# A change to a kernel

A Trainium2 kernel in Tile for eight cores. Each change is traced through the code before it is run; then its result is given, and at the end why.

## The inputs

From the reference program:

~~~python
D_MODEL = 1024
BATCH = 1
SEQ = 512
DEPTH = 2
CTX_LEN = 256
GRID_W = 64
RMS_EPS = 1e-6
D_FF = 4 * D_MODEL
RW_HEADS = 8
RW_HEAD_DIM = 64
RW_WIDTH = RW_HEADS * RW_HEAD_DIM
RW_DECAY_RANK = 64
RW_ICLR_RANK = 64
RW_GATE_RANK = 128
RW_VRES_RANK = 32
RW_GN_EPS = 64e-5
RW_SPLIT = (RW_WIDTH, 2 * RW_WIDTH, 3 * RW_WIDTH,
            3 * RW_WIDTH + RW_DECAY_RANK,
            3 * RW_WIDTH + 2 * RW_DECAY_RANK,
            3 * RW_WIDTH + 2 * RW_DECAY_RANK + RW_ICLR_RANK,
            3 * RW_WIDTH + 2 * RW_DECAY_RANK + 2 * RW_ICLR_RANK)
RW_COLS = 3 * RW_WIDTH + 2 * RW_DECAY_RANK + 2 * RW_ICLR_RANK + RW_GATE_RANK
GLA_HEADS = 4
GLA_DK = 64
GLA_DV = 128
GLA_KW = GLA_HEADS * GLA_DK
GLA_VW = GLA_HEADS * GLA_DV
GLA_QKV_W = 2 * GLA_KW + GLA_VW
GLA_GATE_RANK = 16
GLA_TAU = 16.0
GLA_CHUNK = 64
GLA_SPLIT = (GLA_QKV_W, GLA_QKV_W + GLA_GATE_RANK, GLA_QKV_W + 2 * GLA_GATE_RANK)
GLA_COLS = GLA_QKV_W + 2 * GLA_GATE_RANK + GLA_VW
~~~

## The kernel

This version passes the check below. Parts that the changes do not touch are left out, as marked.

~~~python
import math
import concourse.bass as bass
import concourse.tile as tile
from concourse import mybir
BF = mybir.dt.bfloat16
F32 = mybir.dt.float32
AF = mybir.ActivationFunctionType
OP = mybir.AluOpType
GROUPS = [list(range(8))]
EIGHT = ("core_a", "core_b", "hbm")
DBG = None
def input_shard_spec():
# ... lines 13 to 38 left out
HALF = (slice(0, 64), slice(64, 128))
LAT = slice(0, 512)
CTX = slice(512, 768)
LO, CO = 2, 516
class Kern:
# ... lines 44 to 55 left out
    def p2(self):
        return self.pp.tile([128, 1024], F32, name="p2", tag="p2", bufs=2)
    def p1(self):
        return self.pp.tile([128, 512], F32, name="p1", tag="p1", bufs=4)
    def mm(self, out, lhsT, rhs, start=True, stop=True):
        return self.nc.tensor.matmul(out, lhsT, rhs, start=start, stop=stop)
    def warm(self, n, behind=None):
        ps = self.p1()
# ... lines 64 to 67 left out
    def act(self, out, in_, func=AF.Copy, **kw):
        i = self.nc.scalar.activation(out, in_, func, **kw)
        if func in (AF.Tanh, AF.Ln):
            assert (func == AF.Tanh) == (self.tset == 0)
            self.after(i, self.tload, False)
            self.tops.append(i)
        return i
    def after(self, a, b, sync=True):
        c = mybir.DependencyClass.Sync if sync else mybir.DependencyClass.NoSync
        self.tc.add_manual_dep(a.ins, b.ins.name, mybir.DependencyInfo(c, mybir.DependencyReason.DATA), reason="order")
    tsets = ("exp_and_others", "natural_log_exp_and_others")
    def table(self, t, behind=()):
        i = self.nc.scalar.preload_act_table_set(self.tsets[t])
        for p in list(self.tops) + list(behind):
            self.after(i, p, False)
        self.tset, self.tload, self.tops = t, i, []
# ... lines 84 to 88 left out
    def allgather(self, dst, src, pat):
        with self.tc.collective(replica_groups=GROUPS, shared_outs=[dst], sems=1) as cc:
            n = cc.remote_dma_broadcast_einops(dst, src, remote_sem=cc.sems[0], repeat=pat)
            cc.wait_inc(cc.sems[0], n, acquire=[dst])
    def alltoall(self, dst, src, pat):
        with self.tc.collective(replica_groups=GROUPS, shared_outs=[dst], sems=1) as cc:
            n = cc.remote_dma_broadcast_einops(dst, src, remote_sem=cc.sems[0], rearrange=pat)
            cc.wait_inc(cc.sems[0], n, acquire=[dst])
# ... lines 97 to 99 left out
        self.act(out, in_, AF.Ln, scale=scale, bias=b)
        self.tops.append(self.act(out, out, AF.Exp, scale=-0.5))
# ... lines 102 to 104 left out
    def consts(self):
# ... lines 106 to 112 left out
        self.idb = cp.tile([128, 128], BF, name="idb")
# ... lines 114 to 120 left out
    def consts_late(self):
# ... lines 122 to 142 left out
        self.selgq = cp.tile([128, 2, 64], BF, name="selgq")
        self.selgk = cp.tile([128, 2, 64], BF, name="selgk")
        nc.vector.tensor_scalar(out=self.selgq[:], in0=selr[:], scalar1=0.5 * 64 ** -0.5, scalar2=None, op0=OP.mult)
        nc.vector.tensor_scalar(out=self.selgk[:], in0=selk[:], scalar1=0.5, scalar2=None, op0=OP.mult)
        idv = cp.tile([128, 128], BF, name="idv")
        nc.vector.tensor_copy(out=idv[:], in_=ident[:])
        nc.vector.tensor_scalar(out=idv[64:128, :], in0=ident[64:128, :], scalar1=0.5, scalar2=None, op0=OP.mult)
        self.idv = idv
# ... lines 151 to 162 left out
        self.fb = []
# ... lines 164 to 169 left out
        inc = cp.tile([128, 64], BF, name="inc")
# ... lines 171 to 177 left out
        self.inc, self.stx = inc, stx
        self.incg = cp.tile([128, 64], BF, name="incg")
        self.after(nc.vector.tensor_scalar(out=self.incg[:], in0=inc[:], scalar1=1.0 / 16, scalar2=None, op0=OP.mult), self.scins, False)
# ... lines 181 to 196 left out
        dv = nc.vector
        mDT = cp.tile([128, 64], BF, name="mDT")
        mMG = cp.tile([128, 128], BF, name="mMG")
        self.after(dv.scalar_tensor_tensor(out=mDT[:], in0=stx[:], scalar=-1.0, in1=m16[:], op0=OP.mult, op1=OP.mult), self.scins, False)
        self.after(dv.tensor_copy(out=mMG[:, 0:64], in_=stx[:]), self.scins, False)
        self.after(dv.tensor_copy(out=mMG[:, 64:128], in_=inc[:]), self.scins, False)
# ... lines 203 to 205 left out
        self.after(dv.tensor_tensor(out=mD[:], in0=stt[:], in1=m16[:], op=OP.mult), self.scins, False)
        self.after(dv.tensor_tensor(out=mL2[:], in0=stt[:], in1=m32[:], op=OP.mult), self.scins, False)
        self.after(dv.tensor_tensor(out=mL1[:], in0=mL2[:], in1=mD[:], op=OP.subtract), self.scins, False)
        self.after(dv.tensor_tensor(out=mL2[:], in0=stt[:], in1=mL2[:], op=OP.subtract), self.scins, False)
        self.mDT, self.mMG, self.mD, self.mL1, self.mL2 = mDT, mMG, mD, mL1, mL2
    def vecs_a(self):
        nc, ins = self.nc, self.ins
        cc = self.cp.tile([16, 128], BF, name="cc")
# ... lines 214 to 223 left out
        self.cc, self.vra, self.xr = cc, vr, xr
    def silu_c(self):
        nc = self.nc
        ps = self.pp.tile([128, 2048], BF, name="pt", tag="p2", bufs=2)
# ... lines 228 to 230 left out
        th = self.cp.tile([128, 2, 8], F32, name="cth")
# ... lines 232 to 242 left out
    def vecs_b(self):
# ... lines 244 to 249 left out
        def dup(nm):
            src = ins[nm]
            src = src[:, 0, :] if len(src.shape) == 3 else src[:, :]
# ... lines 253 to 276 left out
    def layer_consts(self, l):
# ... lines 278 to 291 left out
        pv = self.sp.tile([128, 8], F32, name="pv", tag="pv", bufs=2)
# ... lines 293 to 295 left out
        self.pv = pv
# ... lines 297 to 303 left out
    def load_proj(self, l, gate):
# ... lines 305 to 307 left out
        t = self.wp.tile([128, 8, 896], BF, name="wproj")
        nc.gpsimd.memset(t[:, :, 784:832], 0.0)
        nc.gpsimd.memset(t[:, :, 848:896], 0.0)
        def ld(c0, n, col):
            src = w[l, :, bass.ds(col, n)] if not isinstance(col, int) else w[l, :, col:col + n]
# ... lines 313 to 324 left out
        self.wproj = t
    def load_gate(self, l, gate):
        nc, pid, w = self.nc, self.pid, self.ins["w_in"]
        t2 = self.wp.tile([128, 8, 320], BF, name="wgate")
# ... lines 329 to 332 left out
        self.wgate = t2
    def load_small(self, l):
# ... lines 335 to 350 left out
        if l == 1:
# ... lines 352 to 354 left out
            vu = self.wp.tile([32, 64], BF, name="wvu")
# ... lines 356 to 381 left out
        ps = self.p1()
# ... lines 383 to 407 left out
    def rstd(self, src, n, scale=1.0):
# ... lines 409 to 411 left out
        ps = self.p1()
# ... lines 413 to 417 left out
    def parts(self, n):
# ... lines 419 to 433 left out
    def residual(self, l, x, m, n, gain, scale=1.0):
# ... lines 435 to 445 left out
    def lowrank(self, h):
        ps = self.p1()
        p3 = ps[:].rearrange("p (j f) -> p j f", j=4)
# ... lines 449 to 453 left out
        stage = self.bp.tile([128, 8, 4, 96], BF, name="stage", tag="stage")
        self.allgather(stage[:], lr[:], "R p k f -> S p R k f")
        return stage
    def gather(self, h, n):
        ev = self.bp.tile([128, 8, 8, 96], BF, name="every", tag="every", bufs=2)
# ... lines 459 to 463 left out
    def proj(self, ev, w, c0, m, k_tiles=8, ctx=True):
        ps = self.p2()
# ... lines 466 to 471 left out
    def perm(self, ap, col):
        if col:
            return ap.rearrange("p (r w) -> p w r", w=64)
        return ap.rearrange("p (w r) -> p w r", r=8)
    def seqv(self, ap):
        return ap.rearrange("p (w r) -> p w r", r=8)
    def projmix(self, ev, c0, m, cols, fb, big=False):
        w = self.wproj
        if big:
            pl = self.p2()
            pc = pl[:, 512:1024]
        else:
            pl, pc = self.p1(), self.p1()
        for k in range(8):
            self.mm(pl[0:m, 0:512], w[:, k, c0:c0 + m], ev[:, :, k, 0:64], start=k == 0, stop=k == 7)
        for k in range(8):
            self.mm(pc[0:m, 0:256], w[:, k, c0:c0 + m], ev[:, :, k, 64:96], start=k == 0, stop=k == 7)
        for rows, col in cols:
            i = self.nc.vector.tensor_copy(out=self.seqv(fb[rows, LO:LO + 512]), in_=self.perm(pl[rows, 0:512], col))
            self.act(fb[rows, CO:CO + 256], pc[rows, 0:256])
        return i
    def mix(self, i, fb):
        ps = self.p2()
        for s, o in ((LAT, LO), (CTX, CO - 512)):
            for n, j in enumerate((1, 0, 2)):
                d = self.dg[:, i, 0 if (j == 2 and i < 4) else j, :]
                self.mm(ps[:, s], d, fb[:, s.start + o + j - 1:s.stop + o + j - 1], start=n == 0, stop=n == 2)
        return ps
# ... lines 500 to 503 left out
        return self.sp.tile(shape, dt, name=name, tag="i%d" % i)
    def mm768(self, ps, lhsT, rhs, m=128, po=0):
        for s in (LAT, CTX):
            self.mm(ps[po:po + m, s], lhsT, rhs[:, s])
    def quad(self, n, fn, chunks=range(12)):
        for c in chunks:
            for h in HALF:
                o, a, b = fn(h, c)
                self.mm(o, a, b)
    def logits(self, f, up, bias):
        ps = self.p2()
        for s in (LAT, CTX):
            w = (s.stop - s.start) // 64
            for h in HALF:
                self.mm(ps[h, s].rearrange("p (c n) -> p c n", n=64), self.e0[h, :],
                        self.us[h, bias, :].unsqueeze(1).broadcast_to([64, w, 64]), True, False)
            for c in range(s.start // 64, s.stop // 64):
                for h in HALF:
                    self.mm(ps[h, 64 * c:64 * c + 64], f[h, 64 * c:64 * c + 64], self.us[h, up, :], False, 64 * c + 64 == s.stop)
        return ps
    def cums(self, lw, mask):
        ps = self.p2()
        self.quad(64, lambda h, c: (ps[h, 64 * c:64 * c + 64], lw[h, c, :], mask[h, :]))
        return ps
# ... lines 528 to 535 stand in the diff
    def c3(self, ap):
        return ap.rearrange("p (c t) -> p c t", t=64)
    def layer(self, l, x, hown, ev, stage):
        nc, sp = self.nc, self.sp
        dv, po = nc.vector, nc.gpsimd
        rcol, gcol = (l == 1), (l == 0)
        full = slice(0, 128)
        A0, A1 = HALF
        n = 96 if l == 0 else 64
        pv = self.pv
        fb = self.fb
        def t768(name, tag=None, dt=BF):
            return sp.tile([128, 768], dt, name=name, tag=tag or name)
        def t12(name, tag=None, dt=BF):
            return sp.tile([128, 12, 64], dt, name=name, tag=tag or name)
        vv, f_wd, f_ad, f_rk = t768("vv"), t768("f_wd"), t768("f_ad"), t768("f_rk")
        f_gd, f_gqk, ald = t768("f_gd"), t768("f_gqk"), t768("ald")
        def silu(out, ps, rows):
            th = t768("th", dt=F32)
            self.act(th[rows, :], ps[rows, 0:768], AF.Tanh, scale=0.5)
            dv.scalar_tensor_tensor(out=out[rows, :], in0=th[rows, :], scalar=1.0, in1=ps[rows, 0:768], op0=OP.add, op1=OP.mult)
        def flip(dst, src, neg=False):
            ps = self.p2()
            self.quad(64, lambda h, c: (ps[h, 64 * c:64 * c + 64], src(h, c), self.idb[h, h]))
            self.act(dst, self.c3(ps[:, 0:768]), AF.Copy, scale=-1.0 if neg else 1.0)
# ... lines 561 to 568 left out
        def cat(t):
            return t[:].rearrange("p d c -> p (d c)")
        def sel(w, src):
            ps = self.p2()
            self.mm768(ps, w, src)
            return ps
        QR = sp.tile([128, 12, 2, 64], BF, name="QR")
        Kb, Bb = t12("Kb", "qs"), t12("Bb")
        kr, rd, rkp, kq, kk = t768("kr"), t768("rd"), t768("rkp"), t768("kq"), t768("kk")
        e1, e2, e3 = t768("e1"), t768("e2"), t768("e3")
        kf, ae, tha = t768("kf"), t768("ae"), t768("tha")
        lw = t12("lw")
        self.table(0)
        with self.tc.manual_schedule(engines={mybir.EngineType.PE, mybir.EngineType.Activation, mybir.EngineType.DVE}):
# ... lines 583 to 592 left out
            thw = t768("thw", dt=F32)
# ... lines 594 to 598 left out
            if l == 1:
                vtmp = t768("vtmp", "Bt")
                vf_ = sp.tile([64, 768], F32, name="vvf", tag="UW")
# ... lines 602 to 615 left out
            lam = self.lastv(ps, "lam")
            self.act(e2[:], ps[:, 0:768], AF.Exp)
            dv.tensor_tensor(out=ae[:], in0=ae[:], in1=e3[:], op=OP.mult)
            if l == 1:
# ... lines 620 to 622 left out
                vds = sp.tile([32, 768], BF, name="vds", tag="Kt")
                dv.tensor_copy(out=vds[:], in_=ps[0:32, 0:768])
            ps = sel(cat(self.selk), f_rk)
            dv.tensor_tensor(out=kr[:], in0=ps[:, 0:768], in1=kf[:], op=OP.mult)
            dv.tensor_tensor(out=Kb[:], in0=self.c3(kr[:]), in1=self.c3(e3[:]), op=OP.mult)
            self.table(1, [sqk])
            psq = sel(self.bdo[:], kq)
            kn = t768("kn", "GQ", F32)
            self.rsq(kn[:], psq[:, 0:768], 1.0, 1)
            ps = self.cums(lw, self.stx)
            self.act(e1[:], ps[:, 0:768], AF.Exp)
            ps = sel(cat(self.selr), f_rk)
            self.act(rd[:], ps[:, 0:768])
            dv.tensor_tensor(out=QR[:, :, 1, :], in0=self.c3(ps[:, 0:768]), in1=self.c3(e2[:]), op=OP.mult)
            pk = sel(cat(self.kks), f_rk)
            dv.tensor_tensor(out=kk[:], in0=pk[:, 0:768], in1=kn[:], op=OP.mult)
            dv.tensor_tensor(out=Bb[:], in0=self.c3(kk[:]), in1=self.c3(ae[:]), op=OP.mult)
            dv.tensor_tensor(out=QR[:, :, 0, :], in0=self.c3(kk[:]), in1=self.c3(e1[:]), op=OP.mult)
        if l == 0:
            self.load_gate(0, gate)
            self.vfirst = self.cp.tile([64, 768], BF, name="vfirst")
            po.tensor_copy(out=self.vfirst[:], in_=vv[A0, :])
            self.ada_load(1, gate)
        else:
            vda = self.bp.tile([32, 8, 768], BF, name="vda", tag="every", bufs=2)
            self.allgather(vda[:], vds[:], "R p f -> S p R f")
        self.load_tail(l, gate)
        DT = t12("DT")
# ... lines 651 to 826 stand in the diff
        bon, gg = self.p1(), self.p1()
        vh = sp.tile([128, 384], BF, name="vh", tag="kk")
        gsb = sp.tile([128, 384], BF, name="gsb", tag="ae")
        bv = sp.tile([128, 384], F32, name="bv", tag="thw")
        for i, h in enumerate(HALF):
            self.mm(bon[h, 0:hw], self.rkw[:], rkp[:, hw * i:hw * i + hw])
            self.mm(gg[h, 0:hw], self.gu[:], f_gd[:, hw * i:hw * i + hw])
            po.tensor_copy(out=vh[h, 0:hw], in_=vv[A0, hw * i:hw * i + hw])
        dv.tensor_tensor(out=bv[:, 0:hw], in0=bon[:, 0:hw], in1=vh[:, 0:hw], op=OP.mult)
        dv.tensor_scalar(out=bv[:, 0:hw], in0=bv[:, 0:hw], scalar1=self.gnb, scalar2=None, op0=OP.add)
        self.act(gsb[:, 0:hw], gg[:, 0:hw])
        yr, yg = self.p1(), self.p1()
        groups = {}
        def ymm(ps, c, lhsT, rhs, last=False):
            h = HALF[c // nh]
            key = (ps.name, h.start)
            o = 64 * (c % nh)
            i = self.mm(ps[h, o:o + 64], lhsT, rhs, key not in groups, last)
            grp = groups.setdefault(key, [])
            if grp:
                self.after(i, grp[0], False)
            if last:
# ... lines 849 to 865 stand in the diff
                if col:
                    fn(ysend[rows, :, 0:48], A0, lambda ap: ap[A0, 0:384].rearrange("p (w r) -> p r w", r=8))
                    fn(ysend[rows, :, 48:64], A1, lambda ap: ap[A1, 0:128].rearrange("p (w r) -> p r w", r=8))
                else:
                    fn(ysend[rows, 0:6, 0:64], A0, lambda ap: ap[A0, 0:384].rearrange("p (r w) -> p r w", w=64))
                    fn(ysend[rows, 6:8, 0:64], A1, lambda ap: ap[A1, 0:128].rearrange("p (r w) -> p r w", w=64))
                fn(ysend[rows, :, 64:96], A1, lambda ap: ap[A1, 128:384].rearrange("p (r w) -> p r w", w=32))
            else:
                for i, h in enumerate(HALF):
                    if col:
# ... lines 876 to 881 stand in the diff
        self.mm(yc[:, 0:hw], self.cen[:], yb[:, 0:hw])
        ysq = sp.tile([128, 384], BF, name="ysq", tag="e1")
        self.act(ysq[:, 0:hw], yc[:, 0:hw], AF.Square)
        var = self.p1()
        self.mm(var[:, 0:hw], self.om[:], ysq[:, 0:hw])
        rv = sp.tile([128, 384], F32, name="rv", tag="th")
        self.rsq(rv[:, 0:hw], var[:, 0:hw], 1.0, 2)
        yn = sp.tile([128, 384], F32, name="yn", tag="GQ")
        ym = sp.tile([128, 384], BF, name="ym", tag="ge2")
        dv.tensor_tensor(out=yn[:, 0:hw], in0=yc[:, 0:hw], in1=rv[:, 0:hw], op=OP.mult)
        dv.scalar_tensor_tensor(out=ym[:, 0:hw], in0=yn[:, 0:hw], scalar=self.gnw, in1=bv[:, 0:hw], op0=OP.mult, op1=OP.add)
        put(A1, gcol, lambda o, h, s: self.act(o, s(yg)))
        put(A0, rcol, lambda o, h, s: dv.tensor_tensor(out=o, in0=s(gsb), in1=s(ym), op=OP.mult))
        if l == 0:
            self.ada(1)
            self.load_proj(1, gate)
# ... lines 898 to 903 stand in the diff
        A1 = slice(64, 128)
        pv = self.pv
        tg = gm[:].rearrange("p r k f -> p (r k) f")
        sq = sp.tile([128, 8, 96], BF, name="sq", tag="sq")
        self.act(sq[:, :, 0:n], ya[:, :, 0:n], AF.Square)
        ps = self.p1()
        p3 = ps[:].rearrange("p (r f) -> p r f", f=128)
        for g in range(4):
            self.mm(p3[:, g, 0:n], self.og[:], sq[:, 2 * g, 0:n], True, False)
# ... lines 913 to 918 stand in the diff
        yg = sp.tile([128, 8, 96], BF, name="yg", tag="qs")
        y4 = yg[A1, :, :].rearrange("p (g j) f -> p g j f", j=2)
        for j in range(2):
            nc.vector.scalar_tensor_tensor(out=y4[:, :, j, 0:n], in0=t4[:, :, j, 0:n], scalar=pv[A1, 5 + j:6 + j],
                                           in1=rg[A1, :, 0:n], op0=OP.mult, op1=OP.mult)
        pa = self.p2()
        pb = self.p2()
        pa3 = pa[:].rearrange("p (r f) -> p r f", f=128)
        pb3 = pb[:].rearrange("p (r f) -> p r f", f=128)
        for j in range(8):
            for r in range(8):
                self.mm(pa3[:, j, 0:n], self.wo[0:64, r, 128 * j:128 * j + 128], ya[0:64, r, 0:n], start=r == 0, stop=r == 7)
# ... lines 931 to 950 left out
        ev = self.gather(h2, n)
# ... lines 952 to 969 left out
        recv = self.bp.tile([128, 8, 8, 96], BF, name="mrecv", tag="every", bufs=2)
        if ctx:
            self.alltoall(recv[:].rearrange("p r k f -> p r (k f)"), send[:].rearrange("p r k f -> p r (k f)"), "R p S f -> S p R f")
        else:
            self.alltoall(recv[:, :, :, 0:n], send[:, :, :, 0:n], "R p S k f -> S p R k f")
        pf = self.p2()
        pf3 = pf[:].rearrange("p (r f) -> p r f", f=128)
        for q in range(2):
            for r in range(8):
                self.mm(pf3[:, 4 * q:4 * q + 4, 0:n], self.idb[:], recv[:, r, 4 * q:4 * q + 4, 0:n], start=r == 0, stop=r == 7)
# ... lines 980 to 986 stand in the diff
        def nt(name, tag=None):
            return sp.tile(shp, BF, name=name, tag=tags[tag or name])
        def bc(m, k=12):
            return m.unsqueeze(1).broadcast_to([128, k, 64])
        D, L1, L2, TT = nt("D"), nt("L1"), nt("L2"), nt("TT0")
        nc.vector.tensor_tensor(out=D[:], in0=X[:], in1=bc(self.mD[:]), op=OP.mult)
        nc.gpsimd.tensor_tensor(out=L1[:], in0=X[:], in1=bc(self.mL1[:]), op=OP.mult)
        nc.gpsimd.tensor_tensor(out=L2[:], in0=X[:], in1=bc(self.mL2[:]), op=OP.mult)
        nc.vector.tensor_tensor(out=TT[:], in0=DT[:], in1=bc(self.ids[:]), op=OP.add)
        def prod(out, lhsT, rhs, eng, add=None):
            for g in (0, 6):
                ps = self.p1()
                for i in range(g, g + 6):
                    for h in HALF:
                        r = self.idb[h, h] if rhs is None else rhs[h, i, 0:64]
                        self.mm(ps[h, 64 * (i - g):64 * (i - g) + 64], lhsT[h, i, 0:64], r)
                p3 = self.c3(ps[:, 0:384])
                o = out[:, g:g + 6, :]
                if add is not None:
                    nc.vector.tensor_tensor(out=o, in0=p3, in1=add[:, g:g + 6, 0:64], op=OP.add)
                elif eng == "a":
# ... lines 1008 to 1013 stand in the diff
        P4 = prod(nt("P4"), P2T, P2, "a")
        T1 = prod(nt("TT1"), P2, TT, "v", add=TT)
        P4T = prod(nt("P4T"), P2, P2T, "a")
        T2 = prod(nt("TT2", "TT0"), P4, T1, "v", add=T1)
        P8 = prod(nt("P8", "P2"), P4T, P4, "a")
        T3 = prod(nt("TT3", "TT1"), P8, T2, "v", add=T2)
        T = prod(nt("Ta", "P2T"), T3, None, "a")
        Y = prod(nt("Ya", "P4"), L1, T3, "v")
        T4 = prod(nt("TT4", "TT0"), T, Y, "v", add=T3)
        T = prod(nt("Tb", "P4T"), T4, None, "a")
        Y = prod(nt("Yb", "P2"), L2, T4, "v")
        return prod(nt("TT5", "TT1"), T, Y, "v", add=T4)
    def body(self):
# ... lines 1027 to 1038 left out
        ps = self.pp.tile([128, 16, 128], BF, name="pxt", tag="p2", bufs=2)
# ... lines 1040 to 1047 left out
        ev = self.gather(h, 96)
        stage = self.lowrank(h)
        self.load_small(0)
        self.vecs_t()
        for l in range(2):
            self.layer_consts(l)
            if l == 1:
                h = self.modulate(l, x, 96, 0, 1)
                ev = self.gather(h, 96)
                stage = self.lowrank(h)
                self.load_small(1)
            self.layer(l, x, h, ev, stage)
        ps = self.p2()
# ... lines 1061 to 1068 left out
~~~

## The check

Each version is built for the chip and then run in the instruction-level simulator with its race detector on. The run must end, and the outputs must be finite and agree with the reference within bounds. A version can fail by a data race, a semaphore race, a deadlock, NaN or inf, wrong values, a read of memory that it has not written, or a refusal by the build. The simulator fills memory that was never written with NaN and refuses most reads of bytes that still belong to an earlier tile. Tile gives a tile its slot at its first write; tiles of one tag take their slots in the order in which the code first writes them, while other ready work may be reordered; a deadlock over slots is found when the kernel is built. The race detector takes semaphore waits and drains, with what follows from them, as order. Queue order serves between TensorE's matmuls and transposes, except in the row-tile case below; on another engine it does not order a compute instruction's write after an earlier compute instruction's read, whatever the distance. It also counts as data races, when nothing orders them, two engines on one PSUM bank and 32-partition quadrant, reads included; two matmuls from different row tiles of one tiling mode into one bank and quadrant; and two Pool instructions in which different Q7 cores both read or both write the same 16 partitions, the cores being counted from each operand's start partition. A wait on an engine's compute instruction covers its earlier compute instructions. Most reads of SBUF or PSUM bytes last written under another tensor's name are refused, padding included.

## Change 1, to the kernel above

~~~diff
--- before.py
+++ after.py
@@ -528,8 +528,9 @@
     def lastv(self, ps, name):
         lam = self.sp.tile([128, 12], F32, name=name)
         v = self.c3(ps[:, 0:768])
-        self.act(lam[0:64, :].unsqueeze(2), v[0:64, :, 63:64], AF.Exp)
-        self.act(lam[64:128, :].unsqueeze(2), v[64:128, :, 0:1], AF.Exp)
+        self.act(lam[0:64, 0:4].unsqueeze(2), v[0:64, 8:12, 63:64], AF.Exp)
+        self.act(lam[0:64, 4:12].unsqueeze(2), v[0:64, 0:8, 63:64], AF.Exp)
+        self.act(lam[64:128, :].unsqueeze(2), v[64:128, ::-1, 0:1], AF.Exp)
         return lam
     FW = [8, 9, 10, 11, 0, 1, 2, 3, 4, 5, 6, 7]
     BW = [11, 10, 9, 8, 7, 6, 5, 4, 3, 2, 1, 0]
@@ -651,176 +652,247 @@
         HT = t12("HT")
         MG = sp.tile([128, 12, 128], BF, name="MG")
         X = t12("X", "lw")
+        V = sp.tile([128, 12, 128], BF, name="V")
+        ZQ = sp.tile([128, 12, 2, 64], BF, name="ZQ")
+        Bt, Kt = t12("Bt"), t12("Kt")
+        lg = t12("lg")
+        ge2, ge3 = t768("ge2"), t768("ge3", "th2")
+        st = {}
         def bc(m, k):
             return m[:].unsqueeze(1).broadcast_to([128, k, m.shape[1]])
         def qr(h, c):
             return QR[h, c, :, :].rearrange("p a t -> p (a t)")
-        ps = self.p2()
-        self.quad(64, lambda h, c: (ps[h, 64 * c:64 * c + 64], QR[h, c, 0, :], Bb[h, c, :]))
-        self.act(X[:], self.c3(ps[:, 0:768]))
-        for g in range(0, 12, 4):
-            ps = self.p1()
-            self.quad(128, lambda h, c: (ps[h, 128 * (c - g):128 * (c - g) + 128], Bb[h, c, :], qr(h, c)), range(g, g + 4))
-            p3 = ps[:].rearrange("p (c t) -> p c t", c=4)
-            dv.tensor_tensor(out=DT[:, g:g + 4, :], in0=p3[:, :, 0:64], in1=bc(self.mDT, 4), op=OP.mult)
-            self.act(HT[:, g:g + 4, :], p3[:, :, 64:128], AF.Copy, scale=-1.0)
-        TT = self.inverse(X, DT)
-        po.tensor_tensor(out=HT[:], in0=HT[:], in1=bc(self.inc, 12), op=OP.mult)
-        V = sp.tile([128, 12, 128], BF, name="V")
-        def values():
-            for a, z in ((0, 8), (8, 12)):
+        def copy(eng, out, in_):
+            if eng == "a":
+                self.act(out, in_)
+            else:
+                dv.tensor_copy(out=out, in_=in_)
+        def four(name, g, lhsT, rhs):
+            ps = st[name] = self.p1()
+            self.quad(128, lambda h, c: (ps[h, 128 * (c - g):128 * (c - g) + 128], lhsT(h, c), rhs(h, c)), range(g, g + 4))
+        def v_mm(g):
+            four("v", g, lambda h, c: vv[:, 64 * c:64 * c + 64], lambda h, c: self.idv[:])
+        def v_ev(g, eng):
+            copy(eng, V[:, g:g + 4, :], st["v"][:].rearrange("p (c t) -> p c t", c=4))
+        def m_mm(g):
+            four("m", g, lambda h, c: Kb[h, c, :], qr)
+        def m_ev(g, eng):
+            copy(eng, MG[:, g:g + 4, :], st["m"][:].rearrange("p (c t) -> p c t", c=4))
+            po.tensor_tensor(out=MG[:, g:g + 4, :], in0=MG[:, g:g + 4, :], in1=bc(self.mMG, 4), op=OP.mult)
+        def f_mm(src):
+            ps = st["f"] = self.p2()
+            self.quad(64, lambda h, c: (ps[h, 64 * c:64 * c + 64], src(h, c), self.idb[h, h]))
+        def f_ev(dst, eng, neg=False):
+            p3 = self.c3(st["f"][:, 0:768])
+            if neg:
+                self.act(dst, p3, AF.Copy, scale=-1.0)
+            else:
+                copy(eng, dst, p3)
+        def inner():
+            four_mm, four_ev = (v_mm, v_ev) if l == 0 else (m_mm, m_ev)
+            gps = self.logits(ald, 1, 3)
+            yield
+            l2 = t768("l2", "GQ", F32)
+            self.act(l2[:], gps[:, 0:768], AF.Abs)
+            self.act(l2[:], l2[:], AF.Exp, scale=-1.0)
+            four_mm(0)
+            yield
+            self.act(l2[:], l2[:], AF.Ln, bias=1.0)
+            four_ev(0, "v")
+            four_mm(4)
+            yield
+            dv.scalar_tensor_tensor(out=lg[:].rearrange("p c t -> p (c t)"), in0=gps[:, 0:768], scalar=0.0, in1=l2[:], op0=OP.min, op1=OP.subtract)
+            four_ev(4, "a")
+            four_mm(8)
+            yield
+            four_ev(8, "a")
+            self.table(0)
+            w = self.wproj
+            ps = self.p2()
+            def pq(o, f, ks):
+                for k in ks:
+                    self.mm(ps[:, o], w[:, k, 640:768], ev[:, :, k, f], start=k == 0, stop=k == 7)
+            pq(LAT, slice(0, 64), range(0, 4))
+            yield
+            pq(LAT, slice(0, 64), range(4, 8))
+            yield
+            pq(CTX, slice(64, 96), range(8))
+            yield
+            dv.tensor_copy(out=self.seqv(fb[5][:, LO:LO + 512]), in_=self.perm(ps[:, 0:512], gcol))
+            self.act(fb[5][:, CO:CO + 256], ps[:, 512:768])
+            pc = self.cums(lg, self.incg)
+            yield
+            self.act(ge3[:], pc[:, 0:768], AF.Exp, scale=-1.0)
+            p5 = self.mix(5, fb[5])
+            yield
+            th = t768("th", dt=F32)
+            self.act(th[:], p5[:, 0:768], AF.Tanh, scale=0.5)
+            self.act(ge2[:], pc[:, 0:768], AF.Exp)
+            st["glam"] = self.lastv(pc, "glam")
+            if l == 0:
+                m_mm(0)
+                yield
+                dv.scalar_tensor_tensor(out=f_gqk[:], in0=th[:], scalar=1.0, in1=p5[:, 0:768], op0=OP.add, op1=OP.mult)
+                m_ev(0, "a")
+                m_mm(4)
+                yield
+                m_ev(4, "a")
+                m_mm(8)
+                yield
+                m_ev(8, "a")
+                f_mm(lambda h, c: QR[h, c, 0, :])
+                yield
+            else:
+                f_mm(lambda h, c: QR[h, c, 0, :])
+                yield
+                dv.scalar_tensor_tensor(out=f_gqk[:], in0=th[:], scalar=1.0, in1=p5[:, 0:768], op0=OP.add, op1=OP.mult)
+            f_ev(ZQ[:, :, 1, :], "a")
+            f_mm(lambda h, c: Bb[h, c, :])
+            yield
+            f_ev(Bt[:], "a", True)
+            f_mm(lambda h, c: Kb[h, c, :])
+            yield
+            f_ev(Kt[:], "v")
+            if l == 1:
                 ps = self.p2()
-                self.quad(128, lambda h, c: (ps[h, 128 * (c - a):128 * (c - a) + 128], vv[:, 64 * c:64 * c + 64], self.idv[:]), range(a, z))
-                self.act(V[:, a:z, :], ps[:, 0:128 * (z - a)].rearrange("p (c t) -> p c t", t=128))
-        if l == 0:
-            values()
-        gps = self.logits(ald, 1, 3)
-        lg = t12("lg")
-        l2 = t768("l2", "GQ", F32)
-        self.act(l2[:], gps[:, 0:768], AF.Abs)
-        self.act(l2[:], l2[:], AF.Exp, scale=-1.0)
-        self.act(l2[:], l2[:], AF.Ln, bias=1.0)
-        dv.scalar_tensor_tensor(out=lg[:].rearrange("p c t -> p (c t)"), in0=gps[:, 0:768], scalar=0.0, in1=l2[:], op0=OP.min, op1=OP.subtract)
-        self.table(0)
-        if l == 1:
+                for s in (LAT, CTX):
+                    for r in range(8):
+                        self.mm(ps[0:64, s], self.vu[:], vda[:, r, s], start=r == 0, stop=r == 7)
+                yield
+                tv = sp.tile([64, 768], BF, name="tv", tag="kq")
+                dvt = sp.tile([64, 768], F32, name="dv", tag="GQ")
+                vfr = self.vfirst
+                dv.tensor_tensor(out=self.seqv(dvt[:, 0:512]), in0=self.perm(vfr[:, 0:512], rcol), in1=self.seqv(vf_[:, 0:512]), op=OP.subtract)
+                dv.tensor_tensor(out=dvt[:, 512:768], in0=vfr[:, 512:768], in1=vf_[:, 512:768], op=OP.subtract)
+                self.act(tv[:], ps[0:64, 0:768], AF.Tanh, scale=0.5, bias=pv[0:64, 4:5])
+                dv.scalar_tensor_tensor(out=dvt[:], in0=tv[:], scalar=1.0, in1=dvt[:], op0=OP.add, op1=OP.mult)
+                dv.scalar_tensor_tensor(out=vv[A0, :], in0=dvt[:], scalar=0.5, in1=vf_[:], op0=OP.mult, op1=OP.add)
+                yield
+                for g in (0, 4, 8):
+                    v_mm(g)
+                    v_ev(g, "va"[g // 4 % 2])
+        qs, ki = t12("qs2", "qs2"), t12("ki")
+        kt, SC = t12("kt", "e2"), t12("SC")
+        KV = t12("KV", "GQ", F32)
+        Gb = t12("Gb", "lg")
+        gs2 = sp.tile([128, 8, 96], BF, name="gsend2", tag="thb2")
+        def outer():
+            ps = sel(cat(self.selgk), f_gqk)
+            yield
+            dv.tensor_tensor(out=ki[:], in0=self.c3(ps[:, 0:768]), in1=self.c3(ge3[:]), op=OP.mult)
+            ps = sel(cat(self.selgq), f_gqk)
+            yield
+            dv.tensor_tensor(out=qs[:], in0=self.c3(ps[:, 0:768]), in1=self.c3(ge2[:]), op=OP.mult)
+            f_mm(lambda h, c: ki[h, c, :])
+            yield
+            f_ev(kt[:], "a")
+            ps = self.mix(3, fb[3])
+            yield
+            thd = t768("thb")
+            self.act(thd[:], ps[:, 0:768], AF.Tanh, scale=0.5)
+            po.tensor_scalar(out=f_gd[:], in0=thd[:], scalar1=0.5, scalar2=0.5, op0=OP.mult, op1=OP.add)
             ps = self.p2()
-            for s in (LAT, CTX):
-                for r in range(8):
-                    self.mm(ps[0:64, s], self.vu[:], vda[:, r, s], start=r == 0, stop=r == 7)
-            tv = sp.tile([64, 768], BF, name="tv", tag="Bt")
-            self.act(tv[:], ps[0:64, 0:768], AF.Tanh, scale=0.5, bias=pv[0:64, 4:5])
-            dvt = sp.tile([64, 768], F32, name="dv", tag="th")
-            vfr = self.vfirst
-            dv.tensor_tensor(out=self.seqv(dvt[:, 0:512]), in0=self.perm(vfr[:, 0:512], rcol), in1=self.seqv(vf_[:, 0:512]), op=OP.subtract)
-            dv.tensor_tensor(out=dvt[:, 512:768], in0=vfr[:, 512:768], in1=vf_[:, 512:768], op=OP.subtract)
-            dv.scalar_tensor_tensor(out=dvt[:], in0=tv[:], scalar=1.0, in1=dvt[:], op0=OP.add, op1=OP.mult)
-            dv.scalar_tensor_tensor(out=vv[A0, :], in0=dvt[:], scalar=0.5, in1=vf_[:], op0=OP.mult, op1=OP.add)
-            values()
-        ZQ = sp.tile([128, 12, 2, 64], BF, name="ZQ")
-        Bt, Kt = t12("Bt"), t12("Kt")
-        flip(ZQ[:, :, 1, :], lambda h, c: QR[h, c, 0, :])
-        flip(Bt[:], lambda h, c: Bb[h, c, :], True)
-        flip(Kt[:], lambda h, c: Kb[h, c, :])
-        for a, z in ((0, 8), (8, 12)):
+            for i in range(12):
+                for h, c in ((A0, self.FW[i]), (A1, self.BW[i])):
+                    self.mm(ps[h, 64 * i:64 * i + 64], kt[h, c, :], V[h, c, 64:128])
+            yield
+            glam = st["glam"]
+            self.act(KV[:], self.c3(ps[:, 0:768]))
+            for i in range(10):
+                po.scalar_tensor_tensor(out=KV[:, i + 1, :], in0=KV[:, i, :], scalar=glam[:, i:i + 1], in1=KV[:, i + 1, :], op0=OP.mult, op1=OP.add)
             ps = self.p2()
-            self.quad(128, lambda h, c: (ps[h, 128 * (c - a):128 * (c - a) + 128], Kb[h, c, :], qr(h, c)), range(a, z))
-            self.act(MG[:, a:z, :], ps[:, 0:128 * (z - a)].rearrange("p (c t) -> p c t", t=128))
-            po.tensor_tensor(out=MG[:, a:z, :], in0=MG[:, a:z, :], in1=bc(self.mMG, z - a), op=OP.mult)
-        self.projmix(ev, 640, 128, [(full, gcol)], fb[5], True)
-        silu(f_gqk, self.mix(5, fb[5]), full)
-        ps = self.cums(lg, self.incg)
-        ge2, ge3 = t768("ge2"), t768("ge3", "th2")
-        self.act(ge2[:], ps[:, 0:768], AF.Exp)
-        self.act(ge3[:], ps[:, 0:768], AF.Exp, scale=-1.0)
-        glam = sp.tile([128, 12], F32, name="glam")
-        g3 = self.c3(ps[:, 0:768])
-        self.act(glam[A0, 0:4].unsqueeze(2), g3[A0, 8:12, 63:64], AF.Exp)
-        self.act(glam[A0, 4:12].unsqueeze(2), g3[A0, 0:8, 63:64], AF.Exp)
-        self.act(glam[A1, :].unsqueeze(2), g3[A1, ::-1, 0:1], AF.Exp)
-        thd = t768("thb")
-        self.act(thd[:], self.mix(3, fb[3])[:, 0:768], AF.Tanh, scale=0.5)
-        dv.tensor_scalar(out=f_gd[:], in0=thd[:], scalar1=0.5, scalar2=0.5, op0=OP.mult, op1=OP.add)
-        ps = self.p2()
-        self.mm768(ps, self.selgq[:].rearrange("p d c -> p (d c)"), f_gqk)
-        qs = t12("qs")
-        dv.tensor_tensor(out=qs[:], in0=self.c3(ps[:, 0:768]), in1=self.c3(ge2[:]), op=OP.mult)
-        ps = self.p2()
-        self.mm768(ps, self.selgk[:].rearrange("p d c -> p (d c)"), f_gqk)
-        ki = t12("ki")
-        dv.tensor_tensor(out=ki[:], in0=self.c3(ps[:, 0:768]), in1=self.c3(ge3[:]), op=OP.mult)
-        ps = self.p2()
-        self.quad(64, lambda h, c: (ps[h, 64 * c:64 * c + 64], MG[h, c, 0:64], V[h, c, 0:64]))
-        dv.tensor_copy(out=ZQ[:, :, 0, :], in_=self.c3(ps[:, 0:768]))
-        UW = sp.tile([128, 12, 128], BF, name="UW")
-        for g in range(0, 12, 4):
-            ps = self.p1()
-            self.quad(128, lambda h, c: (ps[h, 128 * (c - g):128 * (c - g) + 128], TT[h, c, :], ZQ[h, c, :, :].rearrange("p a t -> p (a t)")), range(g, g + 4))
-            p3 = ps[:].rearrange("p (c t) -> p c t", c=4)
-            if g == 4:
-                dv.tensor_copy(out=UW[:, g:g + 4, :], in_=p3)
-            else:
-                self.act(UW[:, g:g + 4, :], p3)
-        Pm, Qb = t12("Pm", "lw"), t12("Qb", "f_wd")
-        ps = self.p2()
-        for s in (LAT, CTX):
-            w = (s.stop - s.start) // 64
-            for h in HALF:
-                self.mm(ps[h, s].rearrange("p (c n) -> p c n", n=64), self.idb[h, h],
-                        self.idb[h, h].unsqueeze(1).broadcast_to([64, w, 64]), True, False)
-            for c in range(s.start // 64, s.stop // 64):
+            self.quad(64, lambda h, c: (ps[h, 64 * c:64 * c + 64], ki[h, c, :], qs[h, c, :]))
+            yield
+            self.act(SC[:], self.c3(ps[:, 0:768]))
+            po.tensor_tensor(out=SC[:], in0=SC[:], in1=bc(self.inc, 12), op=OP.mult)
+            po.memset(gs2[A0, :, :], 0.0)
+            pg = self.p2()
+            for s in ([LAT, CTX] if l == 0 else [LAT]):
+                f = slice(0, 64) if s is LAT else slice(64, 96)
+                for k in range(8):
+                    self.mm(pg[A1, s], self.wgate[:, k, 256:320], ev[:, :, k, f], start=k == 0, stop=k == 7)
+                    if k % 2:
+                        yield
+                p3 = pg[A1, s].rearrange("p (s f) -> p s f", s=8)
+                tg = sp.tile([128, 512], F32, name="thg", tag="thw")
+                t3 = tg[A1, 0:s.stop - s.start].rearrange("p (s f) -> p s f", s=8)
+                self.act(t3, p3, AF.Tanh, scale=0.5)
+                dv.scalar_tensor_tensor(out=gs2[A1, :, f], in0=t3, scalar=1.0, in1=p3, op0=OP.add, op1=OP.mult)
+        inn, out_ = inner(), outer()
+        with self.tc.manual_schedule(engines={mybir.EngineType.PE, mybir.EngineType.Activation, mybir.EngineType.DVE}):
+            ps = self.p2()
+            self.quad(64, lambda h, c: (ps[h, 64 * c:64 * c + 64], QR[h, c, 0, :], Bb[h, c, :]))
+            self.act(X[:], self.c3(ps[:, 0:768]))
+            for g in range(0, 12, 4):
+                ps = self.p1()
+                self.quad(128, lambda h, c: (ps[h, 128 * (c - g):128 * (c - g) + 128], Bb[h, c, :], qr(h, c)), range(g, g + 4))
+                p3 = ps[:].rearrange("p (c t) -> p c t", c=4)
+                dv.tensor_tensor(out=DT[:, g:g + 4, :], in0=p3[:, :, 0:64], in1=bc(self.mDT, 4), op=OP.mult)
+                self.act(HT[:, g:g + 4, :], p3[:, :, 64:128], AF.Copy, scale=-1.0)
+            TT = self.inverse(X, DT, lambda: next(inn, None))
+            po.tensor_tensor(out=HT[:], in0=HT[:], in1=bc(self.inc, 12), op=OP.mult)
+            for _ in inn:
+                pass
+            for g, e in ((0, "v"), (6, "a")):
+                ps = self.p1()
+                self.quad(64, lambda h, c: (ps[h, 64 * (c - g):64 * (c - g) + 64], MG[h, c, 0:64], V[h, c, 0:64]), range(g, g + 6))
+                copy(e, ZQ[:, g:g + 6, 0, :], self.c3(ps[:, 0:384]))
+            next(out_)
+            UW = sp.tile([128, 12, 128], BF, name="UW")
+            for g, e in ((0, "a"), (4, "v"), (8, "a")):
+                ps = self.p1()
+                self.quad(128, lambda h, c: (ps[h, 128 * (c - g):128 * (c - g) + 128], TT[h, c, :], ZQ[h, c, :, :].rearrange("p a t -> p (a t)")), range(g, g + 4))
+                copy(e, UW[:, g:g + 4, :], ps[:].rearrange("p (c t) -> p c t", c=4))
+            next(out_)
+            Pm, Qb = t12("Pm", "lw"), t12("Qb", "f_wd")
+            for s in (slice(0, 384), slice(384, 768)):
+                a, z = s.start // 64, s.stop // 64
+                ps = self.p1()
                 for h in HALF:
-                    self.mm(ps[h, 64 * c:64 * c + 64], UW[h, c, 64:128], Bt[h, c, :], False, 64 * c + 64 == s.stop)
-        self.act(Pm[:], self.c3(ps[:, 0:768]))
-        ps = self.p2()
-        for c in range(12):
-            for h in HALF:
-                self.mm(ps[h, 64 * c:64 * c + 64], Kt[h, c, :], V[h, c, 0:64], True, False)
-                self.mm(ps[h, 64 * c:64 * c + 64], Bt[h, c, :], UW[h, c, 0:64], False, True)
-        dv.tensor_copy(out=Qb[:], in_=self.c3(ps[:, 0:768]))
-        St = t12("St", "kf")
-        po.memset(St[A0, 8, :], 0.0)
-        po.memset(St[A1, 11, :], 0.0)
-        for i in range(11):
-            for h, order in ((A0, self.FW), (A1, self.BW)):
-                a, bb = order[i], order[i + 1]
+                    self.mm(ps[h, 0:384].rearrange("p (c n) -> p c n", n=64), self.idb[h, h],
+                            self.idb[h, h].unsqueeze(1).broadcast_to([64, 6, 64]), True, False)
+                for c in range(a, z):
+                    for h in HALF:
+                        self.mm(ps[h, 64 * (c - a):64 * (c - a) + 64], UW[h, c, 64:128], Bt[h, c, :], False, c + 1 == z)
+                self.act(Pm[:, a:z, :], self.c3(ps[:, 0:384]))
                 ps = self.p1()
-                self.mm(ps[h, 0:64], self.idb[h, h], Qb[h, a, :], True, False)
-                self.mm(ps[h, 0:64], Pm[h, a, :], St[h, a, :], False, True)
-                if h is A0:
-                    dv.tensor_scalar(out=St[h, bb, :], in0=ps[h, 0:64], scalar1=lam[h, a:a + 1], scalar2=None, op0=OP.mult)
-                else:
-                    self.act(St[h, bb, :], ps[h, 0:64], AF.Copy, scale=lam[h, a:a + 1])
-        Rp = t12("Rp", "tha")
-        ps = self.p2()
-        self.quad(64, lambda h, c: (ps[h, 64 * c:64 * c + 64], UW[h, c, 64:128], HT[h, c, :]))
-        dv.tensor_tensor(out=Rp[:], in0=self.c3(ps[:, 0:768]), in1=QR[:, :, 1, :], op=OP.add)
-        gs = self.bp.tile([128, 8, 2, 96], BF, name="gsend", tag="stage")
-        gs2 = sp.tile([128, 8, 96], BF, name="gsend2", tag="SC")
-        po.memset(gs2[A0, :, :], 0.0)
-        parts = [LAT, CTX] if l == 0 else [LAT]
-        for j in (2, 0, 1):
-            rows, w = (A1, slice(256, 320)) if j == 2 else (full, slice(128 * j, 128 * j + 128))
-            pg = self.p2()
-            for s in parts:
-                f = slice(0, 64) if s is LAT else slice(64, 96)
-                pgv = pg[rows, s]
-                for k in range(8):
-                    self.mm(pgv, self.wgate[:, k, w], ev[:, :, k, f], start=k == 0, stop=k == 7)
-                p3 = pgv.rearrange("p (s f) -> p s f", s=8)
-                o = gs2[rows, :, f] if j == 2 else gs[:, :, j, f]
-                if j == 2:
-                    tg = sp.tile([128, 512], F32, name="thg", tag="thw")
-                    t3 = tg[rows, 0:s.stop - s.start].rearrange("p (s f) -> p s f", s=8)
-                    self.act(t3, p3, AF.Tanh, scale=0.5)
-                    dv.scalar_tensor_tensor(out=o, in0=t3, scalar=1.0, in1=p3, op0=OP.add, op1=OP.mult)
-                else:
-                    self.act(o, p3, AF.Tanh, scale=0.5)
+                for c in range(a, z):
+                    for h in HALF:
+                        o = ps[h, 64 * (c - a):64 * (c - a) + 64]
+                        self.mm(o, Kt[h, c, :], V[h, c, 0:64], True, False)
+                        self.mm(o, Bt[h, c, :], UW[h, c, 0:64], False, True)
+                dv.tensor_copy(out=Qb[:, a:z, :], in_=self.c3(ps[:, 0:384]))
+            next(out_)
+            St = t12("St", "kf")
+            po.memset(St[:, 0, :], 0.0)
+            def steps(i):
+                return ((A0, self.FW[i]), (A1, self.BW[i]))
+            def seed(i):
+                ps = self.p1()
+                for h, c in steps(i):
+                    self.mm(ps[h, 0:64], self.idb[h, h], Qb[h, c, :], True, False)
+                return ps
+            nxt = seed(0)
+            for i in range(11):
+                ps = nxt
+                for h, c in steps(i):
+                    self.mm(ps[h, 0:64], Pm[h, c, :], St[h, i, :], False, True)
+                dv.tensor_scalar(out=St[:, i + 1, :], in0=ps[:, 0:64], scalar1=lam[:, i:i + 1], scalar2=None, op0=OP.mult)
+                if i < 10:
+                    nxt = seed(i + 1)
+                next(out_, None)
+                if i == 2:
+                    Rp = t12("Rp", "tha")
+                    pr = self.p2()
+                    self.quad(64, lambda h, c: (pr[h, 64 * c:64 * c + 64], UW[h, c, 64:128], HT[h, c, :]))
+                    dv.tensor_tensor(out=Rp[:], in0=self.c3(pr[:, 0:768]), in1=QR[:, :, 1, :], op=OP.add)
+            for _ in out_:
+                pass
         self.table(1)
-        kt = t12("kt", "e2")
-        flip(kt[:], lambda h, c: ki[h, c, :])
-        SC = t12("SC")
-        ps = self.p2()
-        self.quad(64, lambda h, c: (ps[h, 64 * c:64 * c + 64], ki[h, c, :], qs[h, c, :]))
-        dv.tensor_tensor(out=SC[:], in0=self.c3(ps[:, 0:768]), in1=bc(self.inc, 12), op=OP.mult)
-        GQ, Gs = t12("GQ", dt=F32), t12("Gs", dt=F32)
-        ps = self.p2()
-        for i in range(12):
-            for h, c in ((A0, self.FW[i]), (A1, self.BW[i])):
-                self.mm(ps[h, 64 * i:64 * i + 64], kt[h, c, :], V[h, c, 64:128])
-        dv.tensor_tensor(out=GQ[:], in0=self.c3(ps[:, 0:768]), in1=glam[:].unsqueeze(2).broadcast_to([128, 12, 64]), op=OP.mult)
-        po.memset(Gs[:, 0, :], 0.0)
-        for i in range(11):
-            dv.scalar_tensor_tensor(out=Gs[:, i + 1, :], in0=Gs[:, i, :], scalar=glam[:, i:i + 1], in1=GQ[:, i, :], op0=OP.mult, op1=OP.add)
-        Gb = t12("Gb", "lg")
-        po.tensor_copy(out=Gb[A0, 8:12, :], in_=Gs[A0, 0:4, :])
-        po.tensor_copy(out=Gb[A0, 0:8, :], in_=Gs[A0, 4:12, :])
-        po.tensor_copy(out=Gb[A1, :, :], in_=Gs[A1, ::-1, :])
-        gm = sp.tile([128, 8, 2, 96], BF, name="gm")
+        glam = st["glam"]
+        dv.tensor_tensor(out=Gb[:, 1:12, :], in0=KV[:, 0:11, :], in1=glam[:, 0:11].unsqueeze(2).broadcast_to([128, 11, 64]), op=OP.mult)
         gg_ = sp.tile([128, 8, 96], BF, name="gg_")
-        with self.tc.collective(replica_groups=GROUPS, shared_outs=[gm[:, :, :, 0:n], gg_[:, :, 0:n]], sems=1) as cc:
-            w = cc.remote_dma_broadcast_einops(gm[:, :, :, 0:n], gs[:, :, :, 0:n], remote_sem=cc.sems[0], rearrange="R p S k f -> S p R k f")
-            w += cc.remote_dma_broadcast_einops(gg_[:, :, 0:n], gs2[:, :, 0:n], remote_sem=cc.sems[0], rearrange="R p S f -> S p R f")
-            cc.wait_inc(cc.sems[0], w, acquire=[gm[:, :, :, 0:n], gg_[:, :, 0:n]])
+        self.alltoall(gg_[:, :, 0:n], gs2[:, :, 0:n], "R p S f -> S p R f")
         nh = 6 if l == 0 else 4
         hw = 64 * nh
         dv.tensor_tensor(out=rkp[:], in0=rd[:], in1=kr[:], op=OP.mult)
@@ -849,17 +921,21 @@
                 for j in grp[1:]:
                     self.after(i, j, False)
             grp.append(i)
-        ends = (nh - 1, 2 * nh - 1)
+        ends = (nh - 1, 2 * nh - 1 if nh == 4 else 10)
         for c in range(2 * nh):
             ymm(yr, c, V[:, c, 0:64], MG[:, c, 64:128])
         for c in range(2 * nh):
             ymm(yr, c, UW[:, c, 0:64], HT[:, c, :])
         for c in range(2 * nh):
-            ymm(yr, c, St[:, c, :], Rp[:, c, :], c in ends)
+            for h, i in ((A0, self.FW.index(c)), (A1, self.BW.index(c))):
+                if i:
+                    ymm(yr, c, St[h, i, :], Rp[h, c, :], c in ends and h is A1)
         for c in range(2 * nh):
             ymm(yg, c, V[:, c, 64:128], SC[:, c, :])
         for c in range(2 * nh):
-            ymm(yg, c, Gb[:, c, :], qs[:, c, :], c in ends)
+            for h, i in ((A0, self.FW.index(c)), (A1, self.BW.index(c))):
+                if i:
+                    ymm(yg, c, Gb[h, i, :], qs[h, c, :], c in ends and h is A1)
         ysend = sp.tile([128, 8, 96], BF, name="ysend", tag="f_ad")
         def put(rows, col, fn):
             if l == 0:
@@ -876,6 +952,14 @@
                         fn(ysend[rows, :, 32 * i:32 * i + 32], h, lambda ap, h=h: ap[h, 0:256].rearrange("p (w r) -> p r w", r=8))
                     else:
                         fn(ysend[rows, 4 * i:4 * i + 4, 0:64], h, lambda ap, h=h: ap[h, 0:256].rearrange("p (r w) -> p r w", w=64))
+        gs = self.bp.tile([128, 8, 2, 96], BF, name="gsend", tag="stage")
+        for j in range(2):
+            pg = self.p2()
+            for s in ([LAT, CTX] if l == 0 else [LAT]):
+                f = slice(0, 64) if s is LAT else slice(64, 96)
+                for k in range(8):
+                    self.mm(pg[:, s], self.wgate[:, k, 128 * j:128 * j + 128], ev[:, :, k, f], start=k == 0, stop=k == 7)
+                self.act(gs[:, :, j, f], pg[:, s].rearrange("p (s f) -> p s f", s=8))
         yb = sp.tile([128, 384], BF, name="yb", tag="Bb")
         dv.tensor_copy(out=yb[:, 0:hw], in_=yr[:, 0:hw])
         yc = self.p1()
@@ -898,6 +982,8 @@
             self.load_gate(1, gate)
         ya = sp.tile([128, 8, 96], BF, name="ya", tag="ki")
         self.alltoall(ya[:, :, 0:n], ysend[:, :, 0:n], "R p S f -> S p R f")
+        gm = sp.tile([128, 8, 2, 96], BF, name="gm")
+        self.alltoall(gm[:, :, :, 0:n], gs[:, :, :, 0:n], "R p S k f -> S p R k f")
         self.tail(l, x, gm, gg_, ya, n)
     def tail(self, l, x, gm, sg, ya, n):
         nc, sp = self.nc, self.sp
@@ -913,6 +999,9 @@
             self.mm(p3[:, g, 0:n], self.og[:], sq[:, 2 * g + 1, 0:n], False, True)
         rg = sp.tile([128, 4, 96], F32, name="rg", tag="ZQ")
         self.rsq(rg[A1, :, 0:n], p3[A1, 0:4, 0:n], 1.0 / 128, 0)
+        self.table(0)
+        self.act(tg[:, :, 0:n], tg[:, :, 0:n], AF.Tanh, scale=0.5)
+        self.table(1)
         t = sp.tile([128, 8, 96], F32, name="tm", tag=("Gs", "QR")[self.alt()])
         nc.vector.tensor_tensor(out=t[A1, :, 0:n], in0=ya[A1, :, 0:n], in1=sg[A1, :, 0:n], op=OP.mult)
         t4 = t[A1, :, :].rearrange("p (g j) f -> p g j f", j=2)
@@ -980,7 +1069,7 @@
         self.residual(l, x, pf3[:, :, 0:n], n, 5)
         if l == 0:
             self.dbg("xl0", x[:])
-    def inverse(self, X, DT):
+    def inverse(self, X, DT, slot):
         nc, sp = self.nc, self.sp
         shp = [128, 12, 64]
         tags = {'D': 'f_wd', 'L1': 'tha', 'L2': 'kf', 'TT0': 'f_ad', 'P2': 'kq', 'P2T': 'ae', 'P4': 'e1', 'TT1': 'kk', 'P4T': 'e3'}
@@ -1008,6 +1097,7 @@
                     self.act(o, p3)
                 else:
                     nc.vector.tensor_copy(out=o, in_=p3)
+            slot()
             return out
         P2 = prod(nt("P2"), DT, D, "a")
         P2T = prod(nt("P2T"), D, DT, "v")
~~~

### Trace

1. The hunks in order.
- `lastv`: the decay tile `lam` now has columns in step order, A0 as chunks 8..11, 0..7 and A1 reversed.
- Layer middle: rebuilt as generators `inner`/`outer` under `manual_schedule` for PE, Activation and DVE. Touches tags GQ, lg, lw, kq, qs2, th2, thb2, thw, e2, kf and PSUM rings p1 (4) and p2 (2). `St` and `KV` go by step, and `Gs`, `GQ` vanish.
- `ymm` loops: the state terms become half-height matmuls; `ends` is 10 for nh=6.
- `gs` is computed later without Tanh, and `gm` gets its own alltoall.
- `tail`: Tanh on `tg` between two table switches.
- `inverse`: a `slot()` callback after each product.

2. Decay order. `lam[0:64, 0:4]` takes chunks 8:12, `lam[0:64, 4:12]` takes 0:8, and A1 takes `v[64:128, ::-1, 0:1]`. `FW` is 8,9,10,11,0..7 and `BW` is 11..0, so column i belongs to step i. The scan uses `scalar1=lam[:, i:i + 1]` with `ps` holding step i in both halves. For i=0, A0 is chunk 8 and A1 is chunk 11; for i=10, chunks 6 and 1. These match.

3. Is the GLA recurrence the same? The old one was Gs[i+1] = g[i]·(Gs[i]+K[i]). The new Pool line gives C[i+1] = g[i]·C[i]+K[i+1] with C[0]=K[0], so C[i]=Gs[i]+K[i]. Then `Gb[:, 1:12, :]` = C[0..10]·g[0..10] = Gs[1..11]. Column 0 is never written; the readers have `if i:`. All operands of the Pool op are in SBUF, so the engine may read them.

4. Slots of the p2 ring in `inverse`. There are 14 `slot()` calls: P2, P2T, P4, T1, P4T, T2, P8, T3, Ta, Ya, T4, Tb, Yb, TT5. The p2 tiles come in the order X product, `gps`, `pq`, `pc`, `p5`, then flips. `pq` takes the slot of the X product, read by `self.act(X[:]...)` earlier. `pc` follows the DVE read of `gps`. `p5` follows the copies to `fb[5]`. The first `f_mm` follows `lastv(pc, "glam")`, and the second follows the read of `p5` into `f_gqk`. Each reader is written before the tile that needs its slot, so no cycle shows here. p1 carries one pending `v`/`m` tile plus the product's tile, within four.

5. Does `tv` with tag kq overwrite P2, P8 or Yb? For l=1 the trips of `inner` are: 1 logits, 2–4 the `m` groups, 5–7 `pq`, 8 `cums`, 9 mix, 10–12 flips, 13 the `vu` product, 14 `tv`. Trip 14 runs in the slot after TT5, whose matmuls have read Yb. `dvt` in GQ follows `l2`'s last read in trip 4, and `KV` follows `dvt`. `UW` takes the tag of `vf_` after trip 14 read it. These close.

6. Tables. Ln in `inner` runs on trip 3 with `tset` 1, and `self.table(0)` comes on trip 5 ahead of the Tanhs. `self.table(1)` follows `outer`. In `tail` Tanh sits between `table(0)` and `table(1)`. The assertion in `act` holds throughout.

7. PSUM in the state scan. `seed(i)` starts `ps[h, 0:64]` with `self.idb[h, h]`; the second matmul adds `Pm[h, c, :]` by `St[h, i, :]`. Row half A0 writes partitions 0..63 and row half A1 writes 64..127, so the two row tiles never share a quadrant. The `quad` calls pair halves in the same way.

8. The `ymm` state loops. The old call was `ymm(yr, c, St[:, c, :], Rp[:, c, :], ...)`, with 128 contraction rows in one pass. The new call is

`for h, i in ((A0, self.FW.index(c)), (A1, self.BW.index(c))): if i: ymm(yr, c, St[h, i, :], Rp[h, c, :], ...)`.

Inside `ymm`, the name `h` is `HALF[c // nh]`, set by the chunk and not by the row half. Take l=0, nh=6, c=0: FW.index(0)=4 and BW.index(0)=11, so both calls are made. The first reads partitions 0..63 (row tile 0), the second 64..127 (row tile 64). Both write `yr[0:64, 0:64]`: the same bank, the same two quadrants, even the same elements. Middle trip c=7: indices 11 and 4, both into `yr[64:128, 64:128]`. Last trip c=11: FW index 3, BW index 0, only A0.

9. Does anything order such a pair? `ymm` adds `self.after(i, grp[0], False)`, and for a last one `self.after(i, j, False)`. False selects `DependencyClass.NoSync`, so no semaphore wait comes of it. What remains is TensorE queue order. The PSUM page of the Trainium skill says that two TensorE writes from different row tiles of one tiling mode into one bank and quadrant raise a collision or give silently wrong sums, and that software has to synchronise them. The stated check counts this as a data race. Both matmuls are 64 rows by 64 columns, hence one tiling mode. The printed accumulations that share a bank in `ymm` before this (`V`, `UW`) use all 128 rows and do not separate the new pairs by a wait; at c=0 the A0 and A1 calls are adjacent. The suspicion stands.

10. The same form is in `ymm(yg, c, Gb[h, i, :], qs[h, c, :], ...)`, with the same pairs in `yg`. By contrast `pg[A1, s]` in `outer` and `pg[:, s]` for `gs` contract all 128 rows.

11. The stop flag: for nh=6 `ends` is (5, 10), and c=11 still issues an A0 call after the stop at c=10. The skill's PSUM page says that `last_mm` has no observable effect on hardware, so there the sum still forms with `start` False. On hardware this alone does not change values.

12. The gate. `gs` now carries raw values in bf16 and `tail` applies Tanh with scale 0.5 after the exchange, elementwise, so the function is unchanged. `tg` is a view of `gm`, written by the alltoall that acquires `gm[:, :, :, 0:n]`, and the Tanh covers `0:n`.

13. Weighing. The slot order, tags, tables and recurrence that can be followed close, and no refusal by the build shows in the printed lines. The row-tile pairs in `yr` and `yg` occur on every schedule, in layer 0 already, with only queue order between them. The forecast is a data race on a PSUM bank between TensorE matmuls of different row tiles, first met in the `yr` state loop.

Verdict before the run: it fails with a data race (chance of passing: 8 in 100).

### Result

The version was refused by the build.

~~~text
ValueError: I-1683: Engine Pool is invalid for TensorScalarPtr instruction. Must be DVE. A scalar_tensor_tensor runs only on the Vector engine (DVE), and the compiler refuses the program. Use nc.vector.scalar_tensor_tensor
~~~

## Trying a fix

The message says that a `scalar_tensor_tensor`, named there as a TensorScalarPtr instruction, was given to Pool and must run on DVE. The change brought in one such call: `po.scalar_tensor_tensor(out=KV[:, i + 1, :], ...)` in `outer`, ten calls per layer, with `po` bound to `nc.gpsimd`. Step 3 asked only whether Pool can reach the operands, not whether it has the instruction. The replaced recurrence into `Gs` ran on `dv`. A repair can issue the same multiply and add on DVE. No other printed `scalar_tensor_tensor` uses `po`; the other printed Pool calls are `tensor_tensor`, `tensor_scalar` with constants, `tensor_copy` and `memset`, which the message's advice does not name. Changing the engine alone keeps the in-place form and the step order of `KV`.

~~~diff
--- before.py
+++ after.py
@@ -800,5 +800,5 @@
             self.act(KV[:], self.c3(ps[:, 0:768]))
             for i in range(10):
-                po.scalar_tensor_tensor(out=KV[:, i + 1, :], in0=KV[:, i, :], scalar=glam[:, i:i + 1], in1=KV[:, i + 1, :], op0=OP.mult, op1=OP.add)
+                dv.scalar_tensor_tensor(out=KV[:, i + 1, :], in0=KV[:, i, :], scalar=glam[:, i:i + 1], in1=KV[:, i + 1, :], op0=OP.mult, op1=OP.add)
             ps = self.p2()
             self.quad(64, lambda h, c: (ps[h, 64 * c:64 * c + 64], ki[h, c, :], qs[h, c, :]))
~~~

The refused instruction now goes to DVE, so this refusal closes. The ten calls join the fixed DVE order after the copy into `KV`, and nothing they need is written later, so no cycle arises. No space is added. The refusal came before any simulation, so the pairs of steps 8 and 9 remain untested: matmuls of row tiles 0 and 64 into one bank and quadrant of `yr` and `yg`, with queue order only. That race is the likely next result. Chance of passing: 12 in 100.

The patched version was refused by the build.

~~~text
ValueError: Not enough space for pool "seq" with 90.375 kb per partition, max_allocated=0 in MemoryType.SB. There was 88.8125 kb per partition left
Pool allocated at kernel.py:52
~~~

### A second try, on top of the first

The Pool refusal is gone; a fault it hid shows. Pool `seq` needs 90.375 kb of 88.8125, 1.5625 kb too much. The printed tags, likely those of this pool, differ from the passing version in two: `qs2` for `qs`, and `thb2` for `gsend2`, each 1536 bytes or 1.5 kb. Dropping one leaves 0.0625 kb missing, so both must go. `qs` returns to tag `qs`: the last reads of `Kb` are in `inner`, which ends before `qs` is written. `gsend2` cannot return to `SC`, now alive beside it, but fits `thb`, whose `thd` is read into `f_gd` earlier. Steps 8 to 10 found a second fault, mended here too: the half-height calls pair row tiles in `yr` and `yg`. The states are put back in chunk order, in `Sc` and `Gb`, for full-height matmuls.

~~~diff
--- before.py
+++ after.py
@@ -772,9 +772,9 @@
                     v_mm(g)
                     v_ev(g, "va"[g // 4 % 2])
-        qs, ki = t12("qs2", "qs2"), t12("ki")
+        qs, ki = t12("qs"), t12("ki")
         kt, SC = t12("kt", "e2"), t12("SC")
         KV = t12("KV", "GQ", F32)
         Gb = t12("Gb", "lg")
-        gs2 = sp.tile([128, 8, 96], BF, name="gsend2", tag="thb2")
+        gs2 = sp.tile([128, 8, 96], BF, name="gsend2", tag="thb")
         def outer():
             ps = sel(cat(self.selgk), f_gqk)
@@ -891,5 +891,13 @@
         self.table(1)
         glam = st["glam"]
-        dv.tensor_tensor(out=Gb[:, 1:12, :], in0=KV[:, 0:11, :], in1=glam[:, 0:11].unsqueeze(2).broadcast_to([128, 11, 64]), op=OP.mult)
+        dv.memset(Gb[A0, 8, :], 0.0)
+        dv.memset(Gb[A1, 11, :], 0.0)
+        dv.tensor_tensor(out=Gb[A0, 9:12, :], in0=KV[A0, 0:3, :], in1=glam[A0, 0:3].unsqueeze(2).broadcast_to([64, 3, 64]), op=OP.mult)
+        dv.tensor_tensor(out=Gb[A0, 0:8, :], in0=KV[A0, 3:11, :], in1=glam[A0, 3:11].unsqueeze(2).broadcast_to([64, 8, 64]), op=OP.mult)
+        dv.tensor_tensor(out=Gb[A1, 0:11, :], in0=KV[A1, 0:11, :][:, ::-1, :], in1=glam[A1, 0:11].unsqueeze(2)[:, ::-1, 0:1].broadcast_to([64, 11, 64]), op=OP.mult)
+        Sc = t12("Sc", "f_wd")
+        dv.tensor_copy(out=Sc[A0, 8:12, :], in_=St[A0, 0:4, :])
+        dv.tensor_copy(out=Sc[A0, 0:8, :], in_=St[A0, 4:12, :])
+        dv.tensor_copy(out=Sc[A1, :, :], in_=St[A1, ::-1, :])
         gg_ = sp.tile([128, 8, 96], BF, name="gg_")
         self.alltoall(gg_[:, :, 0:n], gs2[:, :, 0:n], "R p S f -> S p R f")
@@ -922,5 +930,5 @@
                     self.after(i, j, False)
             grp.append(i)
-        ends = (nh - 1, 2 * nh - 1 if nh == 4 else 10)
+        ends = (nh - 1, 2 * nh - 1)
         for c in range(2 * nh):
             ymm(yr, c, V[:, c, 0:64], MG[:, c, 64:128])
@@ -928,13 +936,9 @@
             ymm(yr, c, UW[:, c, 0:64], HT[:, c, :])
         for c in range(2 * nh):
-            for h, i in ((A0, self.FW.index(c)), (A1, self.BW.index(c))):
-                if i:
-                    ymm(yr, c, St[h, i, :], Rp[h, c, :], c in ends and h is A1)
+            ymm(yr, c, Sc[:, c, :], Rp[:, c, :], c in ends)
         for c in range(2 * nh):
             ymm(yg, c, V[:, c, 64:128], SC[:, c, :])
         for c in range(2 * nh):
-            for h, i in ((A0, self.FW.index(c)), (A1, self.BW.index(c))):
-                if i:
-                    ymm(yg, c, Gb[h, i, :], qs[h, c, :], c in ends and h is A1)
+            ymm(yg, c, Gb[:, c, :], qs[:, c, :], c in ends)
         ysend = sp.tile([128, 8, 96], BF, name="ysend", tag="f_ad")
         def put(rows, col, fn):
~~~

Taking out two tags of 1.5 kb brings 90.375 down to 87.375 kb, under 88.8125. `Sc` uses the slot of `Qb`, dead after the scan, so it adds nothing. Every matmul into `yr` and `yg` then contracts 128 rows, and the zeros at chunks 8 and 11 replace the skipped steps. Risks are the chained reversed slices, left-out users of the reused tags, and a slot cycle or race that neither refusal let the check reach. Chance of passing: 66 in 100.

The patched version passed the check.

The run shows that the Vector engine, the smaller pool and the chunk-order hunk together get this kernel through the check; it was not run on a chip. The patch cures the fault. It gives up the Pool recurrence and the half-height `ymm` calls. "Both must go" is too strong: one tag and 64 bytes elsewhere would do. That the tags belong to `seq` was a guess at left-out lines. No run tested the chunk-order hunk alone, so it is not proven.

## Why change 1 failed

The builder refuses an instruction on an engine that lacks it: a `scalar_tensor_tensor` runs only on the Vector engine. The rule comes from the message. Before the change the recurrence was issued as `dv.scalar_tensor_tensor`, and that protected it.

The second refusal is one of space. Tiles of one tag share that tag's slots, each sized to the largest of them, and a pool needs the sum of these slots over its tags. A new tag therefore costs its full size, even when its tile is never alive beside a tile that already has a slot.

On a chip. The build refuses this version, so no program exists and nothing reaches a chip.

The trace in hindsight. Step 3 met the very line and passed it: "All operands of the Pool op are in SBUF, so the engine may read them." It tested the memory and assumed the opcode. The change had moved the operation from `dv` to `po`, and that contrast raises the question.

Step 1 listed `qs2` and `thb2` among the touched tags, but no step added up the space. Step 13's "no refusal by the build shows in the printed lines" is therefore false for the instruction; the total of the pool rests on left-out lines too.

Steps 8 to 10 followed another fault: row halves A0 and A1 writing one region of `yr` and `yg`, with only TensorE queue order between them. Under the stated check that is likely a data race, but both refusals came before any simulation, so it was never run. The patched version does not have it: it gathers `St` into `Sc`, builds `Gb` by chunk and calls `ymm` once per chunk over all 128 rows.

Step 7's last sentence is too broad: `v_mm` gives `quad` operands of all 128 rows, so no two row halves are paired there. It does not bear on the refusals.

To carry over. When a change moves an operation to another engine, check that the engine has that instruction form, not only that it can reach the operands: a `scalar_tensor_tensor` belongs on the Vector engine. When it adds tags, add up the pool as well.
